# Two-layer trunk: state-space block, attention, squared-ReLU MLPs and layer norms

A Trainium2 kernel in Tile, and a series of changes to it. Each change is traced through the code, then its result is given.

The kernel carries a 512 by 1024 activation through a state-space block, an MLP, attention and a second MLP. Weight tiles other than `w_dt` arrive in the fixed order of the list `stream`: `emit_w` loads each tile from the sync queue and splits it into a high and a low float32r part, and `mm3` adds three matmul products into a PSUM bank. The state-space block loops over eight groups of four heads and four chunks of 128 tokens, while `Filler` interleaves projections of the next group. PSUM is shared as two tags, `mm` and `bg`, of four banks each, and every SBUF tag has a fixed number of slots. Dependencies follow from the reads and writes of each tile, and `add_manual_dep` and `issue_after` add ordering edges on top.

## The inputs

The reference program's inputs, by name, type and shape:

~~~text
x: float32 [1, 512, 1024]
ssm_w_in: float32 [1, 1024, 6176]
ssm_conv_w: float32 [1, 4, 4096]
ssm_conv_b: float32 [1, 4096]
ssm_dt_bias: float32 [1, 32]
ssm_a_log: float32 [1, 32]
ssm_d: float32 [1, 32]
ssm_norm_w: float32 [1, 2048]
ssm_w_out: float32 [1, 2048, 1024]
sb_w_k: float32 [1024, 1024]
sb_w_v: float32 [1024, 1024]
sb_w_q: float32 [1, 1024, 1024]
sb_w_o: float32 [1, 1024, 1024]
mlp_w1: float32 [2, 1024, 4096]
mlp_w2: float32 [2, 4096, 1024]
ln_mix_g: float32 [2, 1024]
ln_mix_b: float32 [2, 1024]
ln_mlp_g: float32 [2, 1024]
ln_mlp_b: float32 [2, 1024]
~~~

## The kernel

This version passes the check below. Parts that the changes do not touch are left out, as marked.

~~~python
from contextlib import ExitStack
import numpy as np
import concourse.bacc as _bacc
import concourse.bass as bass
import concourse.tile as tile
from concourse import bass_utils, mybir
from concourse._compat import with_exitstack
from concourse.masks import make_identity
F32 = mybir.dt.float32
F32R = mybir.dt.float32r
AF = mybir.ActivationFunctionType
ALU = mybir.AluOpType
PSUM = bass.MemoryType.PSUM
P = 128
T = 512
D = 1024
KD = D // P
NT = T // P
DI = 2048
G = 8
H = 32
HP = 64
NS = 128
FF = 4096
AH = 16
ALPHA = (2 * 2) ** 0.25
LN_EPS = 1e-5
RMS_EPS = 1e-5
@with_exitstack
def trunk(ctx: ExitStack, tc: tile.TileContext, io):
    nc = tc.nc
    cp = ctx.enter_context(tc.tile_pool(name="cp", bufs=1))
    ap = ctx.enter_context(tc.tile_pool(name="ap", bufs=5))
    wp = ctx.enter_context(tc.tile_pool(name="wp", bufs=4))
    lp = ctx.enter_context(tc.tile_pool(name="lp", bufs=2))
    ps = ctx.enter_context(tc.tile_pool(name="ps", bufs=4, space=PSUM))
    def psum(tag, shape, name):
        return ps.tile(shape, F32, tag=tag, name=name, bufs=4)
    def act_tile(name, dt=F32, shape=(P, KD, T)):
        return ap.tile(list(shape), dt, tag="act", name=name, bufs=5)
    def act_pair(name):
        return act_tile(name + "h", F32R), act_tile(name + "l", F32R)
    def f(x):
        return x.bitcast(F32)
    nc.scalar.preload_act_table_set("natural_log_exp_and_others")
    mhalf = cp.tile([P, 1], F32, name="mhalf")
    cw = cp.tile([P, 32, 4], F32, name="cw")
    cb_ = cp.tile([P, 32], F32, name="cbias")
    hv = cp.tile([P, 3, H], F32, name="hv")
    nw = cp.tile([P, 16], F32, name="nw")
    ones_r = cp.tile([P, P], F32R, name="ones_r")
    one = f(ones_r)
    nc.vector.memset(one, 1.0)
    warm = psum("bg", [P, 4, P], "warm")
    for _ in range(14):
        nc.tensor.matmul(warm, ones_r, ones_r.unsqueeze(1).to_broadcast([P, 4, P]), start=True, stop=True)
    ident = cp.tile([P, P], F32, name="ident")
    make_identity(nc, ident)
    tri_le = cp.tile([P, P], F32R, name="tri_le")
    nc.gpsimd.affine_select(tri_le, one, pattern=[[1, P]], compare_op=ALU.is_ge, fill=0.0,
                            base=0, channel_multiplier=-1)
    tri_gt = cp.tile([P, P], F32R, name="tri_gt")
    nc.gpsimd.affine_select(tri_gt, one, pattern=[[-1, P]], compare_op=ALU.is_gt, fill=0.0,
                            base=0, channel_multiplier=1)
    none_r = cp.tile([P, P], F32R, name="none_r")
    nc.vector.tensor_scalar(none_r, one, -1.0, None, ALU.mult)
    ntri_ge = cp.tile([P, P], F32R, name="ntri_ge")
    nc.gpsimd.affine_select(ntri_ge, f(none_r), pattern=[[-1, P]], compare_op=ALU.is_ge, fill=0.0,
                            base=0, channel_multiplier=1)
    nc.gpsimd.memset(mhalf, -0.5)
    stream = []
    marks = []
    for g in range(G):
        if g == 0:
# ... lines 75 to 82 left out
    M_ORDER = (0, 4, 1, 5, 2, 6, 3, 7)
    def w1_tile(layer, i):
        return io["w1"][layer, 8 * (i // 8) + M_ORDER[i % 8]]
    def w2_items(layer, q):
        def b(row, n, s):
            return io["w2"][layer, q // 2, n, 4 * (q % 2) + 2 * row + s]
# ... lines 89 to 100 left out
    def mlp_stream(layer):
        for q in range(4):
            for m in range(8):
                stream.append(w1_tile(layer, 8 * q + m))
            for items in w2_items(layer, q).values():
                stream.extend(items)
    marks.append(len(stream))
    mlp_stream(0)
    marks.append(len(stream))
    v_at = (0, 2, 4)
    stream += [io["w_v"][0, j] for j in range(2)] + [io["w_qk"][0, j] for j in range(2)]
    for m in range(KD - 1):
        stream += [io["w_qk"][m + 1, j] for j in range(2)]
        if m in v_at:
            stream += [io["w_v"][v_at.index(m) + 1, j] for j in range(2)]
    alt_o = len(stream) + 3
    stream += [io["w_o"][0, i] for i in range(4)] + [w1_tile(1, 0)]
    stream += [io["w_o"][1, i] for i in range(4)] + [w1_tile(1, 1)]
    marks.append(len(stream))
    mlp_stream(1)
    del stream[marks[2]:marks[2] + 2]
    marks.append(len(stream))
    ready = []
    taken = [0]
    extra = [None, 0, 0, True, 0]
    alt = {}
    sums = {}
    depth = [2]
    def emit_w():
        i = len(ready)
        pool, e = extra[:2]
        if i >= extra[4]:
            pool = None
        use = pool is not None and e > 0 and i % (4 + e) >= 4
        px, b = (pool, e) if use else (wp, 4)
        sfx = "x" if use else ""
        rb = extra[2]
        def fetch(src, tag=None):
            if tag is not None:
                raw = pool.tile([P, 1024], F32, tag=tag, name=f"{tag}{i}", bufs=2)
            elif pool is not None and i % (2 + rb) >= 2:
                raw = pool.tile([P, 1024], F32, tag="rawx", name=f"wr{i}", bufs=rb)
            else:
                raw = wp.tile([P, 1024], F32, tag="raw", name=f"wr{i}", bufs=2)
            nc.sync.dma_start(raw, src)
            return raw
        item = stream[i]
        if not isinstance(item, tuple):
            raw = fetch(item)
        elif item[0] == "t1":
            raw = sums[item[1]] = fetch(item[2], "rawa")
            nc.vector.tensor_sub(raw, raw, fetch(item[3]))
        elif item[0] == "t2":
            raw = fetch(item[2], "rawc")
            nc.vector.tensor_sub(raw, raw, sums[item[1]])
            sums[item[1]] = raw
        else:
            raw = fetch(item[2])
            if item[0] == "t3":
                nc.vector.tensor_sub(raw, sums[item[1]], raw)
            else:
                nc.vector.tensor_sub(raw, raw, sums[item[1]])
        if i in alt:
            hi, lo = alt[i](i)
        else:
            hi = px.tile([P, 1024], F32R, tag="hi" + sfx, name=f"wh{i}", bufs=b)
            lo = px.tile([P, 1024], F32R, tag="lo" + sfx, name=f"wl{i}", bufs=b)
        nc.scalar.copy(hi, raw)
        eng = nc.gpsimd if extra[3] and i % 4 == 1 else nc.vector
        eng.tensor_sub(lo, raw, f(hi))
        ready.append((hi, lo))
    def prefetch(n):
        while len(ready) < min(len(stream), taken[0] + n):
            emit_w()
    def load_w(src):
        i = taken[0]
        assert str(stream[i]) == str(src), (i, stream[i], src)
        prefetch(1 + depth[0])
        taken[0] += 1
        return ready[i]
    def mm3(out, a, b, start, stop, skip=False):
        nc.tensor.matmul(out, a[0], b[0], start=start, stop=False, skip_group_check=skip)
        nc.tensor.matmul(out, a[0], b[1], start=False, stop=False, skip_group_check=skip)
        return nc.tensor.matmul(out, a[1], b[0], start=False, stop=stop, skip_group_check=skip)
    def proj(out, w, r, c0=0, c1=T):
        for _ in proj_steps(out, w, r, c0, c1):
            pass
    def proj_steps(out, w, r, c0=0, c1=T):
        for k in range(KD):
            c = slice(k * P, (k + 1) * P)
            mm3(out[:, c0:c1], (w[0][:, c], w[1][:, c]), (r[0][:, k, c0:c1], r[1][:, k, c0:c1]),
                k == 0, k == KD - 1)
            yield 1.0
    class Filler:
# ... lines 195 to 197 left out
        def add(self, gen):
            self.queue.append(gen)
        def run(self, n):
            self.left += n
            while self.queue and self.left > 0:
                try:
                    self.left -= next(self.queue[0])
                except StopIteration:
                    self.queue.pop(0)
            if not self.queue:
                self.left = 0.0
        def finish(self, gen):
            while gen in self.queue:
                if next(self.queue[0], None) is None:
                    self.queue.pop(0)
        def drain(self):
            for gen in self.queue:
                for _ in gen:
                    pass
            self.queue.clear()
            self.left = 0.0
    def proj_tok(out, w2, r, t, ncol):
        for _ in proj_tok_steps(out, w2, r, t, ncol):
            pass
    def proj_tok_steps(out, w2, r, t, ncol):
        for k in range(KD):
# ... lines 224 to 227 left out
            yield ncol / T
    def tok_out(name, act, srcs, v, first, tags, groups=None, after=None):
        nk = srcs.shape[1]
        for n in range(2):
            pts = [psum(tags[n], [P, T], f"{name}_{n}{t}") for t in range(NT)]
            ws = [None] * nk
            def step(i, t):
                if ws[i] is None:
                    ws[i] = load_w(srcs[n, i])
# ... lines 237 to 272 left out
    class Norm:
        def __init__(self, v, idx, name, final=False):
            self.v, self.idx, self.name, self.final = v, idx, name, final
            self.sums = idx % 2 == 1
            self.rs = lp.tile([P, NT], F32, tag="rs", name=f"{name}_rs", bufs=2)
            if self.sums:
                x = lp.tile([P, NT, 14], F32, tag="sums", name=f"{name}_sums", bufs=1)
                self.sm, self.nm, self.sq = x[:, :, 0:2], x[:, :, 2:3], x[:, :, 4:6]
                self.junk = None
            else:
                self.st = lp.tile([P, NT, 2, 6], F32, tag="st", name=f"{name}_st", bufs=1)
                self.mv = lp.tile([P, NT, 2], F32, tag="mv", name=f"{name}_mv", bufs=1)
            self.hl = None
            self.rows = None
        def load_rows(self, make, width=D):
            self.rows = []
            for c0 in range(0, D, width):
                seg = [c0, c0 + width]
                for j in range(2):
                    r = make(j, c0)
                    nc.scalar.dma_start(r, io["lnrow"][self.idx, j, c0:c0 + width].partition_broadcast(P))
                    seg.append(r)
                self.rows.append(seg)
        def __call__(self, grp):
# ... lines 297 to 312 left out
            nc.gpsimd.tensor_tensor(rs, rs, mhalf.to_broadcast([P, t1 - t0]), op=ALU.pow)
            def shift(t, c0, c1, w):
                vs = v[:, t, c0:c1]
                if self.sums:
                    nc.vector.scalar_tensor_tensor(vs, vs, self.nm[:, t, :], w, ALU.add, ALU.mult)
                else:
                    nc.vector.scalar_tensor_tensor(vs, vs, self.mv[:, t, 0:1], w, ALU.subtract, ALU.mult)
            def scale(t, c0, c1, b):
                vs = v[:, t, c0:c1]
                self.end = nc.vector.scalar_tensor_tensor(vs, vs, self.rs[:, t:t + 1], b, ALU.mult, ALU.add)
# ... lines 323 to 333 left out
            for t in grp:
                for c0, c1, w, b in self.rows:
                    scale(t, c0, c1, b)
        def turn(self, grp):
            if self.final:
                return
            v, nm = self.v, self.name
            t0, t1 = grp[0], grp[-1] + 1
            if self.hl is None:
                self.hl = act_pair(f"{nm}_h")
            hh, hl = self.hl
            w = (t1 - t0) * P
            for mm in range(KD // 2):
                pt = psum("bg", [P, 2, w], f"{nm}_b{mm}{t0}")
                for j in range(2):
                    m = 2 * mm + j
                    for t in grp:
                        nc.tensor.transpose(pt[:, j, (t - t0) * P:(t - t0 + 1) * P], v[:, t, m * P:(m + 1) * P], ident)
                ms = slice(2 * mm, 2 * mm + 2)
                cs = slice(t0 * P, t1 * P)
                nc.scalar.copy(hh[:, ms, cs], pt)
                nc.vector.tensor_sub(hl[:, ms, cs], pt, f(hh[:, ms, cs]))
    PAIRS = [(0, 1), (2, 3)]
# ... lines 357 to 364 left out
    def mlp(layer, ln, nxt, pts):
        v, h_ = ln.v, ln.hl
        W = P * 2
# ... lines 368 to 370 left out
        with tc.tile_pool(name=f"mlp{layer}", bufs=1, reuse_waits="tile") as mp:
            extra[:] = [mp, 2, 0, False, marks[1 + 2 * layer]]
            depth[0] = 4
            def add(row, n, pts, stats=False, js=(0, 1)):
                for j in js:
                    t = rows[row][j]
                    vs = v[:, t, n * T:(n + 1) * T]
                    if (t, n) not in started:
                        started.add((t, n))
                        nc.vector.scalar_tensor_tensor(vs, vs, ALPHA, pts[j], ALU.mult, ALU.add)
                    elif stats:
                        nc.vector.scalar_tensor_tensor(vs, vs, 1.0, pts[j], ALU.mult, ALU.add,
                                                       accum_out=nxt.sm[:, t, n:n + 1])
                    else:
                        nc.vector.tensor_add(vs, pts[j], vs)
            for q in range(4):
                last = q == 3
                R = act_tile(f"r{layer}{q}")
                L = act_tile(f"l{layer}{q}", F32R).rearrange("p (a k) (b t) -> p a (k b) t", a=4, b=2)
                def part(nm):
                    return mp.tile([P, 4, W], F32R, tag=nm, name=f"{nm}{layer}{q}")
                A = {nm: (part("h" + nm), L[:, i] if i < 4 else part("l" + nm))
                     for i, nm in enumerate(("P1", "P5", "P6", "P7", "P2", "P3", "P4"))}
                def evac(m, pt):
                    r = R[:, m, :]
                    nc.scalar.activation(r, pt, AF.Relu)
                    nc.scalar.activation(r, r, AF.Square)
                def prepare(c):
                    ks, k2 = slice(2 * c, 2 * c + 2), slice(4 + 2 * c, 6 + 2 * c)
                    a11, a21, a12, a22 = R[:, ks, cols[1]], R[:, ks, cols[2]], R[:, k2, cols[1]], R[:, k2, cols[2]]
                    s1, s2 = (mp.tile([P, 2, W], F32, tag=nm, name=f"{nm}{layer}{q}{c}") for nm in ("u1", "u2"))
# ... lines 402 to 427 left out
                def bank(tag, nm):
                    return [psum(tag, [P, T], f"{nm}{layer}{q}{j}") for j in range(2)]
                def product(nm, pts, start=True, js=(0, 1), mid=None, ws=None):
                    ah, al = A[nm]
                    ws = {} if ws is None else ws
                    for s in range(2):
                        if s not in ws:
                            ws[s] = load_w(items[nm][s])
                        if s == 1 and mid is not None:
                            mid()
                        for kk in range(2):
                            k, c = 2 * s + kk, slice(kk * T, (kk + 1) * T)
                            for j in js:
                                x = slice(j * P, (j + 1) * P)
                                end = mm3(pts[j], (ah[:, k, x], al[:, k, x]), (ws[s][0][:, c], ws[s][1][:, c]),
                                          start and k == 0, k == 3, skip=True)
                    return ws, end
# ... lines 445 to 450 left out
                X = bank("bg", "X")
                product("P1", X)
                add(1, 0, X)
                Y = bank("bg", "Y")
# ... lines 455 to 463 left out
                Z = bank("mm", "Z")
                product("P4", Z)
                add(2, 0, Z)
                if last:
# ... lines 468 to 472 left out
                    def row1(j):
                        add(1, 1, Y, True, (j,))
                        nxt((rows[1][j],))
                    by_token("P7", X, row2)
                else:
                    product("P7", X, False)
                    add(2, 0, X)
                    add(2, 1, X)
                Z = bank("mm", "V")
                if last and not nxt.final:
                    nxt(rows[2])
                    with tc.issue_after(nxt.end.ins):
                        product("P2", Z)
                        add(1, 0, Z, True)
                        product("P3", Y, False, mid=lambda: nxt.turn(rows[2]))
                        add(1, 1, Y, True)
                        nxt(rows[1])
                        nxt.turn(rows[1])
                    continue
                product("P2", Z)
# ... lines 493 to 495 left out
                else:
                    product("P3", Y, False)
                    add(1, 1, Y)
        extra[:] = [None, 0, 0, False, 0]
        depth[0] = 2
    def ssm(sp, nxt_ln):
        x_h, x_l = act_pair("x_")
        def load_dt():
            raw = wp.tile([P, 1024], F32, tag="raw", name="wdt", bufs=2)[:, :KD * H]
            nc.sync.dma_start(raw, io["w_dt"])
            raw = raw.rearrange("p (k h) -> p k h", k=KD)
            w = [wp.tile([P, 1024], F32R, tag=t, name=f"wdt{t}", bufs=4) for t in ("hi", "lo")]
# ... lines 508 to 529 left out
        CH = [P, NT, H]
        B4 = [P, 2, 4, HP]
        S4 = [P, 4, P]
        def pair(name, shape, tag, bufs):
            return tuple(sp.tile(shape, F32R, tag=tag + s, name=name + s, bufs=bufs) for s in "hl")
        def small(name, dt=F32):
            return sp.tile(CH, dt, name=name)
        def tmp(name):
            return sp.tile([P, T], F32, tag="xt", name=name, bufs=2).rearrange("p (a c h) -> p a c h", a=4, c=NT)
        dt = small("dt")
        da_h = small("da_h", F32R)
        da_l = small("da_l", F32R)
        E = small("E")
        bdec = small("bdec")
        dec_s = small("dec_s")
        def time_steps():
            w = wdt
            pd = psum("mm", [P, T], "pdt")
            proj(pd, w, x_)
            dT = sp.tile([P, T], F32, tag="cacc", name="dT", bufs=3)
            nc.scalar.copy(dT, pd)
            pdt = psum("bg", [P, NT, P], "pdtt")
            for t in range(NT):
                nc.tensor.transpose(pdt[:, t, :], dT[:, t * P:(t + 1) * P], ident)
            t1, t2 = tmp("dtt1"), tmp("dtt2")
            u, e, den, q = t1[:, 0], t1[:, 1], t1[:, 2], t1[:, 3]
            nc.vector.tensor_tensor(u, pdt[:, :, :H], hv[:, 0, :].unsqueeze(1).to_broadcast(CH), op=ALU.add)
            nc.scalar.activation(e, u, AF.Abs)
            nc.scalar.activation(e, e, AF.Exp, scale=-1.0)
            nc.vector.tensor_scalar(den, e, 2.0, None, ALU.add)
            nc.vector.reciprocal(den, den)
            nc.vector.tensor_mul(e, e, den)
            nc.vector.tensor_mul(q, e, e)
            nc.vector.tensor_scalar(den, q, 1.0 / 15.0, None, ALU.mult)
            for n in range(6, 0, -1):
                nc.vector.scalar_tensor_tensor(den, den, 1.0 / (2 * n + 1), q, ALU.add, ALU.mult)
            nc.vector.scalar_tensor_tensor(e, den, 1.0, e, ALU.add, ALU.mult)
            nc.vector.tensor_scalar(u, u, 0.0, None, ALU.max)
            nc.vector.scalar_tensor_tensor(dt, e, 2.0, u, ALU.mult, ALU.add)
            ea = t2[:, 0, 0, :]
            nc.scalar.activation(ea, hv[:, 1, :], AF.Exp)
            da = t2[:, 1]
            nc.vector.scalar_tensor_tensor(da, dt, -1.0, ea.unsqueeze(1).to_broadcast(CH), ALU.mult, ALU.mult)
            nc.vector.tensor_copy(da_h, da)
            nc.vector.tensor_sub(da_l, da, f(da_h))
            pa = psum("bg", CH, "pacs")
            pt_ = psum("bg", CH, "ptot")
            for o, l in ((pa, tri_le), (pt_, ones_r)):
                nc.tensor.matmul(o, l, da_h, start=True, stop=False)
                nc.tensor.matmul(o, l, da_l, start=False, stop=True)
            nc.scalar.activation(E, pa, AF.Exp)
            nc.scalar.activation(bdec, pt_, AF.Exp)
            dd = t2[:, 2]
            nc.scalar.copy(dd, pa)
            nc.vector.tensor_tensor(dd, pt_, dd, op=ALU.subtract)
            nc.scalar.activation(dec_s, dd, AF.Exp)
        batch = {"silu": [], "exp": []}
        def table_order(kind, ins):
            for other in batch["exp" if kind == "silu" else "silu"]:
                tc.add_manual_dep(ins.ins, other.ins.name,
                                  mybir.DependencyInfo(mybir.DependencyClass.NoSync, mybir.DependencyReason.DATA),
                                  reason="activation table order")
            batch[kind].append(ins)
        def conv(pt, ch, name):
            acc = sp.tile([P, T], F32, tag="cacc", name=f"ca_{name}", bufs=3)
# ... lines 595 to 600 left out
        def v4(t):
            return t.rearrange("p c (h d) -> p c h d", h=4)
        def v3(t):
            return t.rearrange("p (h d) -> p h d", h=4)
        class Group:
            def __init__(self, g):
                self.g = g
        def in_bc(q, j):
            g, nm = q.g, "BC"[j]
            w = load_w(io["w_bc"][g, j])
            pt = psum("mm", [P, T], f"p{nm}{g}")
            yield from proj_steps(pt, w, x_)
            acc = conv(pt, 16 + 8 * j + g, f"{nm}{g}")
            hl = pair(f"{nm}{g}", [P, T], nm, 1 + j)
            nc.vector.tensor_copy(hl[0], acc)
            nc.vector.tensor_sub(hl[1], acc, f(hl[0]))
            if j == 1:
                q.C = hl
                return
            q.B = hl
            pt = psum("bg", [P, NT, P], f"pbt{g}")
            for c in range(NT - 1):
                nc.tensor.transpose(pt[:, c, :], acc[:, c * P:(c + 1) * P], ident)
            q.bt = pair(f"bt{g}", [P, NT - 1, P], "bt", 1)
            nc.scalar.copy(q.bt[0], pt[:, :NT - 1, :])
            nc.vector.tensor_sub(q.bt[1], pt[:, :NT - 1, :], f(q.bt[0]))
        def in_x(q, j):
            g = q.g
            if j == 0:
                q.xs = []
            w = load_w(io["w_x"][2 * g + j])
            pt = psum("mm", [P, T], f"px{g}{j}")
            yield from proj_steps(pt, w, x_)
            q.xs.append(conv(pt, 2 * g + j, f"x{g}{j}"))
        def in_xt(q):
            g = q.g
            q.xd = sp.tile([P, NT, 4, 2, HP], F32R, tag="xd", name=f"xd{g}", bufs=1)
            q.xe = pair(f"xe{g}", [P, NT - 1, 256], "xe", 1)
            q.dx = sp.tile([P, NT, 256], F32, tag="dx", name=f"dx{g}", bufs=1)
            hs = slice(4 * g, 4 * g + 4)
            for cc in range(2):
# ... lines 642 to 649 left out
                xt = sp.tile([P, T], F32, tag="xt", name=f"xt{g}{cc}", bufs=2).rearrange("p (c d) -> p c d", c=2)
# ... lines 651 to 659 left out
        def in_z(q):
# ... lines 661 to 663 left out
            for j in range(2):
                w = load_w(io["w_z"][g, j])
                for tp in range(2):
                    for i in range(2):
                        ts_ = slice((2 * tp + i) * P, (2 * tp + i + 1) * P)
                        for k in range(4):
                            kk = 4 * j + k
                            c = slice(k * 256, (k + 1) * 256)
                            mm3(pts[tp][:, i, :], (x_h[:, kk, ts_], x_l[:, kk, ts_]), (w[0][:, c], w[1][:, c]),
                                i == 0 and kk == 0, kk == KD - 1, skip=True)
                            yield 0.5
            for tp in range(2):
                sz = sp.tile([P, 2, 256], F32, tag="sz", name=f"sz{g}{tp}", bufs=2)
                table_order("silu", nc.scalar.activation(sz, pts[tp], AF.Silu))
                q.sz.append(sz)
        def decays(q, cs=range(NT)):
            g = q.g
            hs = slice(4 * g, 4 * g + 4)
            if cs[0] == 0:
                q.dec = []
            for c in cs:
                nm = f"{g}_{c}"
                dm = pair(f"dm{nm}", S4, "dm", 1)
                for o, i in zip(dm, (da_h, da_l)):
                    nc.gpsimd.affine_select(o, f(i[:, c, hs]).unsqueeze(2).to_broadcast(S4), pattern=[[0, 4], [1, P]],
                                            compare_op=ALU.is_ge, fill=0.0, base=0, channel_multiplier=-1)
                pseg = psum("bg", S4, f"sg{nm}")
                nc.tensor.matmul(pseg, tri_gt, dm[0], start=True, stop=False)
                nc.tensor.matmul(pseg, tri_gt, dm[1], start=False, stop=True)
                dec = sp.tile(S4, F32, tag="dec", name=f"dec{nm}", bufs=4)
                table_order("exp", nc.scalar.activation(dec, pseg, AF.Exp))
                q.dec.append(dec)
        def scores(q):
            g = q.g
            pcb = psum("bg", [P, NT, P], f"cb{g}")
            for c in range(NT):
                cs = slice(c * P, (c + 1) * P)
                mm3(pcb[:, c, :], (q.B[0][:, cs], q.B[1][:, cs]), (q.C[0][:, cs], q.C[1][:, cs]), True, True)
            q.cbm = sp.tile([P, NT, P], F32, tag="cbm", name=f"cbm{g}", bufs=1)
            nc.scalar.copy(q.cbm, pcb)
            nc.gpsimd.affine_select(q.cbm, q.cbm, pattern=[[0, NT], [1, P]], compare_op=ALU.is_ge, fill=0.0,
                                    base=0, channel_multiplier=-1)
            q.pr = [None] * NT
            q.W = [None] * NT
        def front(q, c):
            g = q.g
            hs = slice(4 * g, 4 * g + 4)
            nm = f"{g}_{c}"
            dec = q.dec[c]
            eng = nc.gpsimd if c == 3 else nc.vector
            eng.tensor_tensor(dec, dec, q.cbm[:, c, :].unsqueeze(1).to_broadcast(S4), op=ALU.mult)
            W = q.W[c] = pair(f"W{nm}", S4, "W", 2)
            nc.scalar.copy(W[0], dec)
            nc.vector.tensor_sub(W[1], dec, f(W[0]))
            if c < NT - 1:
                pst = psum("bg", [P, 256], f"st{nm}")
                mm3(pst, (q.bt[0][:, c, :], q.bt[1][:, c, :]), (q.xe[0][:, c, :], q.xe[1][:, c, :]), True, True)
                if c == 0:
                    q.prev = sp.tile([P, 256], F32, tag="prev", name=f"pv{nm}", bufs=1)
                    nc.vector.tensor_copy(q.prev, pst)
                else:
                    nc.gpsimd.tensor_tensor(v3(q.prev), v3(q.prev),
                                            bdec[:, c, hs].unsqueeze(2).to_broadcast([P, 4, HP]), op=ALU.mult)
                    nc.vector.tensor_add(q.prev, pst, q.prev)
                nprev = q.prev
                pr = q.pr[c + 1] = pair(f"pr{nm}", [P, 256], "pr", 2)
                nc.scalar.copy(pr[0], nprev)
                nc.vector.tensor_sub(pr[1], nprev, f(pr[0]))
        def back(q, c):
            g = q.g
            hs = slice(4 * g, 4 * g + 4)
            cs = slice(c * P, (c + 1) * P)
            nm = f"{g}_{c}"
            if c == 0:
                q.yg = sp.tile([P, NT, 256], F32, tag="yg", name=f"yg{g}", bufs=1)
                q.ss = sp.tile([P, NT], F32, tag="ss", name=f"ss{g}", bufs=2)
            W, pr = q.W[c], q.pr[c]
            yc = q.yg[:, c, :]
            if c > 0:
                po = psum("bg", [P, 256], f"po{nm}")
                mm3(po, (q.C[0][:, cs], q.C[1][:, cs]), pr, True, True)
                nc.vector.tensor_tensor(v3(yc), v3(po), E[:, c, hs].unsqueeze(2).to_broadcast([P, 4, HP]), op=ALU.mult)
                nc.gpsimd.tensor_add(yc, yc, q.dx[:, c, :])
            py = psum("bg", [P, 4, 2, HP], f"py{nm}")
            for h in range(4):
                xh = q.xd[:, c, h, :, :].rearrange("p s d -> p (s d)")
                ph = py[:, h, :, :].rearrange("p s d -> p (s d)")
                nc.tensor.matmul(ph, W[0][:, h, :], xh, start=True, stop=False)
                nc.tensor.matmul(py[:, h, 0, :], W[1][:, h, :], q.xd[:, c, h, 0, :], start=False, stop=True)
            yl = sp.tile([P, 256], F32, tag="yl", name=f"yl{nm}", bufs=1)
            nc.scalar.copy(v3(yl), py[:, :, 1, :])
            nc.gpsimd.tensor_add(yc, yl, yc if c > 0 else q.dx[:, c, :])
            nc.vector.tensor_tensor(v3(yc), py[:, :, 0, :], v3(yc), op=ALU.add)
# ... lines 757 to 761 left out
        def finish(q, parts=1):
            g, yg = q.g, q.yg
            n = NT // parts
            for i in range(parts):
                cs = range(i * n, i * n + n)
                ss = q.ss[:, i * n:i * n + n]
                nc.gpsimd.tensor_scalar(ss, ss, 1.0 / 256.0, RMS_EPS, ALU.mult, ALU.add)
                nc.gpsimd.tensor_tensor(ss, ss, mhalf.to_broadcast([P, n]), op=ALU.pow)
                for c in cs:
                    nc.vector.tensor_scalar(yg[:, c, :], yg[:, c, :], q.ss[:, c:c + 1], None, ALU.mult)
                for j in range(2):
                    kt = 2 * g + j
                    pt = psum("bg", [P, n * P], f"pyt{g}{j}{i}")
                    for ci, c in enumerate(cs):
                        nc.tensor.transpose(pt[:, ci * P:(ci + 1) * P], yg[:, c, j * P:(j + 1) * P], ident)
                    ts_ = slice(i * n * P, (i + 1) * n * P)
                    oh, ol = yT[0][:, kt % 8, ts_], yT[1][:, kt % 8, ts_]
                    nc.scalar.activation(oh, pt, AF.Copy, scale=nw[:, kt:kt + 1])
                    nc.vector.scalar_tensor_tensor(ol, pt, nw[:, kt:kt + 1], f(oh), ALU.mult, ALU.subtract)
        fill = Filler()
        def run(gen):
            for _ in gen:
                pass
        cur = Group(0)
        time_steps()
        run(in_bc(cur, 0))
        run(in_bc(cur, 1))
        run(in_x(cur, 0))
        run(in_x(cur, 1))
        decays(cur)
        in_xt(cur)
        v = None
        for g in range(G):
            if g % 4 == 0:
                yT = act_pair(f"yT{g}")
            nxt = Group(g + 1) if g + 1 < G else None
            q = cur
            if nxt:
                fill.add(in_bc(nxt, 0))
                fill.add(in_bc(nxt, 1))
            fill.add(in_z(q))
            if nxt:
                fill.add(in_x(nxt, 0))
                fill.add(in_x(nxt, 1))
            scores(q)
            fill.run(4)
            front(q, 0)
            fill.run(5)
            front(q, 1)
            fill.run(5)
            back(q, 0)
            fill.run(4)
            front(q, 2)
            fill.run(4)
            back(q, 1)
            fill.run(4)
            front(q, 3)
            fill.run(4)
            back(q, 2)
            fill.run(4)
            back(q, 3)
            fill.drain()
            if nxt:
                in_xt(nxt)
# ... lines 826 to 830 left out
            if g == G - 1:
                def in_xd(i):
                    x = sp.tile([P, 2, 1024], F32R, tag="xd", name=f"wx{i}", bufs=1)
                    return x[:, 0, :], x[:, 1, :]
                def in_yd(i):
                    return tuple(sp.tile([P, 1024], F32R, tag=t, name=f"w{t}{i}", bufs=1) for t in ("dx", "yg"))
                alt[marks[0] - 4] = in_xd
                alt[marks[0] - 3] = in_yd
            if g % 4 == 3:
                half = g // 4
                if half == 0:
                    v = act_tile("v", F32, (P, NT, D))
                    nc.sync.dma_start(v, io["x"].rearrange("(t p) d -> p t d", p=P))
                    nxt_ln.v = v
                else:
                    nxt_ln.load_rows(lambda j, c0: sp.tile(S4, F32, tag="dec", name=f"lnr{j}{c0}", bufs=4)
                                     .rearrange("p a c -> p (a c)"), T)
                yt = yT
                tok_out(f"so{half}", lambda k, t: tuple(y[:, k, t * P:(t + 1) * P] for y in yt),
                        io["w_so"][half], v, half == 0, ("mm", "mm"),
                        PAIRS if half else None, nxt_ln if half else None)
            cur = nxt
    def attention(ln, nxt):
        v, h_ = ln.v, ln.hl
        qn = [512, 384, 256, 128]
        units = [(m, hd, b) for m in range(KD) for hd in range(2) for b in range(3)]
        blocks = [(2, 3), (1,), (0,)]
        with tc.tile_pool(name="att", bufs=2, reuse_waits="tile") as at:
# ... lines 859 to 862 left out
            def pair(name, shape, tag, bufs):
                return tuple(at.tile(shape, F32R, tag=tag + s, name=name + s, bufs=bufs) for s in "hl")
            def v_alloc(pp):
                vp[pp] = at.tile([P, NT, 2, 4, 64], F32R, tag="vp", name=f"vp{pp}", bufs=2)
                return [load_w(io["w_v"][pp, j]) for j in range(2)]
            def vp_w(i):
                x = at.tile([P, 2, 1024], F32R, tag="vp", name=f"wvp{i}", bufs=2)
                return x[:, 0, :], x[:, 1, :]
            def qk_w(i):
                return tuple(at.tile([P, 1024], F32R, tag=n + "2", name=f"w{n}{i}", bufs=2) for n in "qk")
# ... lines 873 to 883 left out
            def qk_evac(m, j, pt):
                nm = "qk"[j]
                a, b = slice(0, 64), slice(64, 128)
                x = at.tile([P, 2, T], F32R, tag=nm + "2", name=f"{nm}{m}", bufs=2)
# ... lines 888 to 907 left out
            def w_out(n, i):
                if (n, i) not in w_o:
                    w_o[n, i] = load_w(io["w_o"][n, i])
                return w_o[n, i]
            def ao_steps(pts, n, tt, ks, first, last):
                for k in ks:
                    w, c = w_out(n, k // 2), slice((k % 2) * T, (k % 2 + 1) * T)
                    for j, t in enumerate(tt):
# ... lines 916 to 918 left out
                        yield 1.0
            def ao(*args):
                for _ in ao_steps(*args):
                    pass
            def ao_early(tt):
                pts = [psum("mm", [P, T], f"ao{t}") for t in tt]
                yield from ao_steps(pts, 0, tt, range(6), 0, 5)
                for j, t in enumerate(tt):
                    vs = v[:, t, 0:T]
                    nc.vector.scalar_tensor_tensor(vs, vs, ALPHA, pts[j], ALU.mult, ALU.add)
            def ao_evac(pts, n, tt):
                for j, t in enumerate(tt):
                    vs = v[:, t, n * T:(n + 1) * T]
                    if n == 0:
                        nc.vector.tensor_add(vs, pts[j], vs)
                    else:
                        nc.vector.scalar_tensor_tensor(vs, vs, ALPHA, pts[j], ALU.mult, ALU.add)
                    nc.vector.bn_stats(nxt.st[:, t, n, :], vs)
            def ao_late(tt, turn):
                p0, p1 = ([psum(("mm", "bg")[n], [P, T], f"al{n}{t}") for t in tt] for n in range(2))
                if turn is None:
                    units_end = pin[0]
                    ao(p0, 0, tt, (6,), 6, 7)
                    w_1.append(load_w(w1_tile(1, 0)))
                    pin[0] = units_end
                with tc.issue_after(pin[0]):
                    if turn is None:
                        ao(p1, 1, tt, range(7), 0, 7)
                        ao(p0, 0, tt, (7,), 6, 7)
                    else:
                        ao(p0, 0, tt, (6, 7), 6, 7)
                    ao_evac(p0, 0, tt)
                    if turn is not None:
                        ao(p1, 1, tt, range(7), 0, 7)
                        w_1.append(load_w(w1_tile(1, 1)))
                        nxt.turn(turn)
                    ao(p1, 1, tt, (7,), 0, 7)
                    ao_evac(p1, 1, tt)
                    nxt(tt)
            def z_stage(u):
                m, hd, b = u
                nm = f"{m}{hd}{b}"
                n = sum(qn[j] for j in blocks[b])
                z = psum("bg", [P, n], f"z{nm}")
                off = 0
                (q, ql), (k, _) = qk[m, 0], qk[m, 1]
# ... lines 965 to 975 left out
                e4 = at.tile([P, T], F32, tag="u", name=f"u{nm}", bufs=2)
# ... lines 977 to 988 left out
            def w_stage(u):
                m, hd, b = u
                nm = f"{m}{hd}{b}"
                z, s = st[u]
                n = z.shape[1]
                sa, sb = st[m, hd, 0][1], st[m, hd, min(b, 1)][1]
                off = 0
                for j in blocks[b]:
                    zj = z[:, off:off + qn[j]]
                    own = [x[:, off:off + qn[j]] for x in s]
                    off += qn[j]
                    terms = []
                    if j == 2:
                        terms = [(P, [x[:, 2 * P:3 * P] for x in sa])]
                    elif j < 2:
                        terms = [((2 - j) * P, [x.rearrange("p (a c) -> p a c", c=P)[:, 0::3, :] for x in sa])]
                    if j == 0:
                        terms.append((P, sb))
                    for c0, tt in terms:
                        for x in tt:
                            nc.tensor.matmul(zj[:, c0:], none_r, x, start=False, stop=False, skip_group_check=True)
                    for i, x in enumerate(own):
                        nc.tensor.matmul(zj, ntri_ge, x, start=False, stop=i == 1, skip_group_check=True)
                w = at.tile([P, T], F32, tag="wf", name=f"wf{nm}", bufs=2)[:, :n]
                nc.scalar.activation(w, z, AF.Exp)
                ws = pair(f"w{nm}", [P, T], "w", 2)
                ws = tuple(x[:, :n] for x in ws)
                nc.scalar.activation(ws[0], z, AF.Exp)
                nc.vector.tensor_sub(ws[1], w, f(ws[0]))
                st[u] = (z, s, ws)
            def pv_stage(u):
# ... lines 1020 to 1030 left out
                if b == 2:
                    r, c = slice(64 * hd, 64 * hd + 64), slice(64 - 64 * hd, 128 - 64 * hd)
                    if hd == 0:
                        st[m] = at.tile([P, T], F32, tag="os", name=f"os{m}", bufs=2)
# ... lines 1035 to 1042 left out
            ident_r = at.tile([P, P], F32R, name="ident_r", bufs=1)
            nc.gpsimd.tensor_copy(ident_r, ident)
            hide = at.tile([P, P], F32R, name="hide", bufs=1)
            nc.gpsimd.memset(f(hide), -1e38)
            nc.gpsimd.affine_select(hide, f(hide), pattern=[[-1, P]], compare_op=ALU.is_ge, fill=0.0,
                                    base=0, channel_multiplier=1)
            qlz = [at.tile([P, 2, T], F32R, name=f"qlz{i}", bufs=1) for i in range(2)]
            for x in qlz:
                nc.gpsimd.memset(f(x[64:128, 0, :]), 0.0)
                nc.gpsimd.memset(f(x[0:64, 1, :]), 0.0)
            w_o, wv_of, w_1, pin = {}, {}, [], [None]
            alt[alt_o] = lambda i: vp_w(i)
            alt[alt_o + 1] = alt[alt_o + 6] = lambda i: qk_w(i)
            wv = v_alloc(0)
            wqk = [load_w(io["w_qk"][0, j]) for j in range(2)]
            pts = [psum("mm", [P, T], f"p{'qk'[j]}0") for j in range(2)]
            for c in range(2):
                for _ in v_half(0, wv, c):
# ... lines 1061 to 1068 left out
            for s in range(len(units) + 3):
                if s < len(units):
                    m, hd, b = units[s]
                    if hd == 0 and b == 0:
                        if m + 1 < KD:
                            fill.drain()
                            fill.add(qk_proj(m + 1, 0))
                            qk_last = qk_proj(m + 1, 1)
                            fill.add(qk_last)
                            if m < KD - 2:
                                fill.add(v_proj(m // 2 + 1, m % 2))
                            step = (24.0 if m < KD - 2 else 16.0) / 18.0
                        else:
                            fill.finish(qk_last)
                    z_stage(units[s])
                fill.run(step)
                if 0 <= s - 2 < len(units):
                    w_stage(units[s - 2])
                fill.run(step)
                if s >= 3:
                    pv_stage(units[s - 3])
                fill.run(step)
                if s - 3 == 6 * (KD - 2) - 1:
                    for tt in PAIRS:
                        fill.add(ao_early(tt))
            fill.drain()
            nxt.load_rows(lambda j, c0: at.tile([P, T], F32, tag=("u", "wf")[j], name=f"lnr{j}{c0}", bufs=2), T)
            ao_late(PAIRS[0], None)
            ao_late(PAIRS[1], PAIRS[0])
            nxt.turn(PAIRS[1])
            pts = mlp_first(1, nxt, w_1)
        extra[:] = [None, 0, 0, False, 0]
        return pts
    lns = [Norm(None, i, f"ln{i}", i == 3) for i in range(2)]
    with tc.tile_pool(name="ssd", bufs=1, reuse_waits="tile") as sp:
        ssm(sp, lns[0])
    lns[1].v = lns[0].v
    mlp(0, lns[0], lns[1], mlp_first(0, lns[0], []))
# ... lines 1107 to 1109 left out
def _mtiles(w, kt=KD):
    k, m = w.shape
    return np.ascontiguousarray(w.reshape(k // P, P, m // P, P).transpose(2, 1, 0, 3))
# ... lines 1113 to 1145 left out
def kernel(**inputs):
# ... lines 1147 to 1149 left out
    for n, v in arrs.items():
        io[n] = nc.dram_tensor(n, v.shape, mybir.dt.from_np(v.dtype), kind="ExternalInput").ap()
    io["out"] = nc.dram_tensor("out", (T, D), F32, kind="ExternalOutput").ap()
# ... lines 1153 to 1158 left out
~~~

## The check

Each version is built for the chip and then run in the instruction-level simulator with its race detector on. The run must end, and the outputs must be finite and agree with the reference within bounds. A version can fail by a data race (a PSUM bank conflict among them), a semaphore race, a deadlock, NaN or inf, wrong values, a read of memory that it has not written, or a refusal by the build. The simulator fills memory that was never written with NaN and refuses most reads of bytes that still belong to an earlier tile. Tile gives a tile its slot at its first write; tiles of one tag take their slots in the order in which the code first writes them, while other ready work may be reordered; a deadlock over slots is found when the kernel is built.

## Change 1, to the kernel above

~~~diff
--- before.py
+++ after.py
@@ -34,6 +34,7 @@
     wp = ctx.enter_context(tc.tile_pool(name="wp", bufs=4))
     lp = ctx.enter_context(tc.tile_pool(name="lp", bufs=2))
     ps = ctx.enter_context(tc.tile_pool(name="ps", bufs=4, space=PSUM))
+    dp = ctx.enter_context(tc.tile_pool(name="dp", bufs=1, space=bass.MemoryType.DRAM))
     def psum(tag, shape, name):
         return ps.tile(shape, F32, tag=tag, name=name, bufs=4)
     def act_tile(name, dt=F32, shape=(P, KD, T)):
@@ -59,9 +60,6 @@
     tri_le = cp.tile([P, P], F32R, name="tri_le")
     nc.gpsimd.affine_select(tri_le, one, pattern=[[1, P]], compare_op=ALU.is_ge, fill=0.0,
                             base=0, channel_multiplier=-1)
-    tri_gt = cp.tile([P, P], F32R, name="tri_gt")
-    nc.gpsimd.affine_select(tri_gt, one, pattern=[[-1, P]], compare_op=ALU.is_gt, fill=0.0,
-                            base=0, channel_multiplier=1)
     none_r = cp.tile([P, P], F32R, name="none_r")
     nc.vector.tensor_scalar(none_r, one, -1.0, None, ALU.mult)
     ntri_ge = cp.tile([P, P], F32R, name="ntri_ge")
@@ -542,6 +540,8 @@
         E = small("E")
         bdec = small("bdec")
         dec_s = small("dec_s")
+        ncs = small("ncs")
+        cs_rows = dp.tile([NT, H, P], F32, name="cs_rows")
         def time_steps():
             w = wdt
             pd = psum("mm", [P, T], "pdt")
@@ -577,6 +577,13 @@
             for o, l in ((pa, tri_le), (pt_, ones_r)):
                 nc.tensor.matmul(o, l, da_h, start=True, stop=False)
                 nc.tensor.matmul(o, l, da_l, start=False, stop=True)
+            pr = psum("mm", [P, P], "pcsr")
+            for i, x in enumerate((da_h, da_l)):
+                nc.tensor.matmul(pr, x.rearrange("p c h -> p (c h)"), tri_le, start=i == 0, stop=i == 1)
+            rows = sp.tile([P, P], F32, name="csr")
+            nc.scalar.copy(rows, pr)
+            nc.sync.dma_start(cs_rows.rearrange("c h t -> (c h) t"), rows)
+            nc.scalar.activation(ncs, pa, AF.Copy, scale=-1.0)
             nc.scalar.activation(E, pa, AF.Exp)
             nc.scalar.activation(bdec, pt_, AF.Exp)
             dd = t2[:, 2]
@@ -676,23 +683,22 @@
                 sz = sp.tile([P, 2, 256], F32, tag="sz", name=f"sz{g}{tp}", bufs=2)
                 table_order("silu", nc.scalar.activation(sz, pts[tp], AF.Silu))
                 q.sz.append(sz)
-        def decays(q, cs=range(NT)):
+        def spread(q, c):
             g = q.g
-            hs = slice(4 * g, 4 * g + 4)
-            if cs[0] == 0:
+            if c == 0:
                 q.dec = []
-            for c in cs:
-                nm = f"{g}_{c}"
-                dm = pair(f"dm{nm}", S4, "dm", 1)
-                for o, i in zip(dm, (da_h, da_l)):
-                    nc.gpsimd.affine_select(o, f(i[:, c, hs]).unsqueeze(2).to_broadcast(S4), pattern=[[0, 4], [1, P]],
-                                            compare_op=ALU.is_ge, fill=0.0, base=0, channel_multiplier=-1)
-                pseg = psum("bg", S4, f"sg{nm}")
-                nc.tensor.matmul(pseg, tri_gt, dm[0], start=True, stop=False)
-                nc.tensor.matmul(pseg, tri_gt, dm[1], start=False, stop=True)
-                dec = sp.tile(S4, F32, tag="dec", name=f"dec{nm}", bufs=4)
-                table_order("exp", nc.scalar.activation(dec, pseg, AF.Exp))
-                q.dec.append(dec)
+            dec = sp.tile(S4, F32, tag="dec", name=f"dec{g}_{c}", bufs=6)
+            nc.sync.dma_start(dec.rearrange("p h t -> p (h t)"),
+                              cs_rows[c, 4 * g:4 * g + 4, :].rearrange("h t -> (h t)").partition_broadcast(P))
+            nc.gpsimd.affine_select(dec, dec, pattern=[[0, 4], [1, P]], compare_op=ALU.is_ge, fill=-1e30,
+                                    base=0, channel_multiplier=-1)
+            q.dec.append(dec)
+        def decays(q):
+            for c, dec in enumerate(q.dec):
+                for h in range(4):
+                    i = 4 * q.g + h
+                    table_order("exp", nc.scalar.activation(dec[:, h, :], dec[:, h, :], AF.Exp,
+                                                            bias=ncs[:, c, i:i + 1]))
         def scores(q):
             g = q.g
             pcb = psum("bg", [P, NT, P], f"cb{g}")
@@ -701,8 +707,6 @@
                 mm3(pcb[:, c, :], (q.B[0][:, cs], q.B[1][:, cs]), (q.C[0][:, cs], q.C[1][:, cs]), True, True)
             q.cbm = sp.tile([P, NT, P], F32, tag="cbm", name=f"cbm{g}", bufs=1)
             nc.scalar.copy(q.cbm, pcb)
-            nc.gpsimd.affine_select(q.cbm, q.cbm, pattern=[[0, NT], [1, P]], compare_op=ALU.is_ge, fill=0.0,
-                                    base=0, channel_multiplier=-1)
             q.pr = [None] * NT
             q.W = [None] * NT
         def front(q, c):
@@ -710,8 +714,7 @@
             hs = slice(4 * g, 4 * g + 4)
             nm = f"{g}_{c}"
             dec = q.dec[c]
-            eng = nc.gpsimd if c == 3 else nc.vector
-            eng.tensor_tensor(dec, dec, q.cbm[:, c, :].unsqueeze(1).to_broadcast(S4), op=ALU.mult)
+            nc.vector.tensor_tensor(dec, dec, q.cbm[:, c, :].unsqueeze(1).to_broadcast(S4), op=ALU.mult)
             W = q.W[c] = pair(f"W{nm}", S4, "W", 2)
             nc.scalar.copy(W[0], dec)
             nc.vector.tensor_sub(W[1], dec, f(W[0]))
@@ -788,6 +791,8 @@
         run(in_bc(cur, 1))
         run(in_x(cur, 0))
         run(in_x(cur, 1))
+        for c in range(NT):
+            spread(cur, c)
         decays(cur)
         in_xt(cur)
         v = None
@@ -803,19 +808,23 @@
             if nxt:
                 fill.add(in_x(nxt, 0))
                 fill.add(in_x(nxt, 1))
+            def first(c):
+                front(q, c)
+                if nxt:
+                    spread(nxt, c)
             scores(q)
             fill.run(4)
-            front(q, 0)
+            first(0)
             fill.run(5)
-            front(q, 1)
+            first(1)
             fill.run(5)
             back(q, 0)
             fill.run(4)
-            front(q, 2)
+            first(2)
             fill.run(4)
             back(q, 1)
             fill.run(4)
-            front(q, 3)
+            first(3)
             fill.run(4)
             back(q, 2)
             fill.run(4)
@@ -843,7 +852,7 @@
                     nc.sync.dma_start(v, io["x"].rearrange("(t p) d -> p t d", p=P))
                     nxt_ln.v = v
                 else:
-                    nxt_ln.load_rows(lambda j, c0: sp.tile(S4, F32, tag="dec", name=f"lnr{j}{c0}", bufs=4)
+                    nxt_ln.load_rows(lambda j, c0: sp.tile(S4, F32, tag="dec", name=f"lnr{j}{c0}", bufs=6)
                                      .rearrange("p a c -> p (a c)"), T)
                 yt = yT
                 tok_out(f"so{half}", lambda k, t: tuple(y[:, k, t * P:(t + 1) * P] for y in yt),
~~~

The change replaces the masked matmul for the decay with running sums written to `cs_rows`, loaded into a six-slot `dec` ring by `spread` one group ahead, and drops `tri_gt` and the `cbm` mask. Two things are to be checked: whether each `dec` slot is reused only after `front` has finished with its earlier tile, and whether the `-1e30` fill makes every masked entry zero after `Exp`.

Each `dec` tile is written by `spread`, exponentiated in place by `decays`, and last read in `front`, which multiplies it and splits it into `W[0]` and `W[1]`. `first(c)` calls `front(q, c)` before `spread(nxt, c)`. With `bufs=6`, `spread(nxt, 0)` and `spread(nxt, 1)` take the two slots outside the current group's four. `spread(nxt, 2)` and `spread(nxt, 3)` take those of chunks 0 and 1, whose last readers are in `front` calls already written. The four `lnr` tiles come after `front(q, 3)` of the last group. Every slot wait is for earlier work, so no circle forms.

The `affine_select` keeps entries with t - p >= 0 and writes `-1e30` elsewhere. The bias, minus the running sum at p, is negligible beside 1e30, and the Trainium skill's page "ScalarE: Activation LUTs" puts exp at about 0 far negative. Kept exponents are sums of `da`, which is `-dt` times a positive rate, so apart from rounding they do not exceed 0. Zero times the unmasked, finite `cbm` is zero, so the mask moves into `dec`.

Verdict: it passes the check.

Result: the version passed the check.

## Change 2, to the kernel above

~~~diff
--- before.py
+++ after.py
@@ -34,6 +34,7 @@
     wp = ctx.enter_context(tc.tile_pool(name="wp", bufs=4))
     lp = ctx.enter_context(tc.tile_pool(name="lp", bufs=2))
     ps = ctx.enter_context(tc.tile_pool(name="ps", bufs=4, space=PSUM))
+    dp = ctx.enter_context(tc.tile_pool(name="dp", bufs=1, space=bass.MemoryType.DRAM))
     def psum(tag, shape, name):
         return ps.tile(shape, F32, tag=tag, name=name, bufs=4)
     def act_tile(name, dt=F32, shape=(P, KD, T)):
@@ -542,6 +543,8 @@
         E = small("E")
         bdec = small("bdec")
         dec_s = small("dec_s")
+        ncs = small("ncs")
+        cs_rows = dp.tile([NT, H, P], F32, name="cs_rows")
         def time_steps():
             w = wdt
             pd = psum("mm", [P, T], "pdt")
@@ -577,6 +580,13 @@
             for o, l in ((pa, tri_le), (pt_, ones_r)):
                 nc.tensor.matmul(o, l, da_h, start=True, stop=False)
                 nc.tensor.matmul(o, l, da_l, start=False, stop=True)
+            pr = psum("mm", [P, P], "pcsr")
+            for i, x in enumerate((da_h, da_l)):
+                nc.tensor.matmul(pr, x.rearrange("p c h -> p (c h)"), tri_le, start=i == 0, stop=i == 1)
+            rows = sp.tile([P, P], F32, name="csr")
+            nc.scalar.copy(rows, pr)
+            nc.sync.dma_start(cs_rows.rearrange("c h t -> (c h) t"), rows)
+            nc.scalar.activation(ncs, pa, AF.Copy, scale=-1.0)
             nc.scalar.activation(E, pa, AF.Exp)
             nc.scalar.activation(bdec, pt_, AF.Exp)
             dd = t2[:, 2]
@@ -682,16 +692,13 @@
             if cs[0] == 0:
                 q.dec = []
             for c in cs:
-                nm = f"{g}_{c}"
-                dm = pair(f"dm{nm}", S4, "dm", 1)
-                for o, i in zip(dm, (da_h, da_l)):
-                    nc.gpsimd.affine_select(o, f(i[:, c, hs]).unsqueeze(2).to_broadcast(S4), pattern=[[0, 4], [1, P]],
-                                            compare_op=ALU.is_ge, fill=0.0, base=0, channel_multiplier=-1)
-                pseg = psum("bg", S4, f"sg{nm}")
-                nc.tensor.matmul(pseg, tri_gt, dm[0], start=True, stop=False)
-                nc.tensor.matmul(pseg, tri_gt, dm[1], start=False, stop=True)
-                dec = sp.tile(S4, F32, tag="dec", name=f"dec{nm}", bufs=4)
-                table_order("exp", nc.scalar.activation(dec, pseg, AF.Exp))
+                dec = sp.tile(S4, F32, tag="dec", name=f"dec{g}_{c}", bufs=4)
+                nc.sync.dma_start(dec.rearrange("p h t -> p (h t)"),
+                                  cs_rows[c, hs, :].rearrange("h t -> (h t)").partition_broadcast(P))
+                for h in range(4):
+                    i = 4 * g + h
+                    table_order("exp", nc.scalar.activation(dec[:, h, :], dec[:, h, :], AF.Exp,
+                                                            bias=ncs[:, c, i:i + 1]))
                 q.dec.append(dec)
         def scores(q):
             g = q.g
@@ -700,9 +707,7 @@
                 cs = slice(c * P, (c + 1) * P)
                 mm3(pcb[:, c, :], (q.B[0][:, cs], q.B[1][:, cs]), (q.C[0][:, cs], q.C[1][:, cs]), True, True)
             q.cbm = sp.tile([P, NT, P], F32, tag="cbm", name=f"cbm{g}", bufs=1)
-            nc.scalar.copy(q.cbm, pcb)
-            nc.gpsimd.affine_select(q.cbm, q.cbm, pattern=[[0, NT], [1, P]], compare_op=ALU.is_ge, fill=0.0,
-                                    base=0, channel_multiplier=-1)
+            nc.vector.tensor_tensor(q.cbm, pcb, f(tri_le).unsqueeze(1).to_broadcast([P, NT, P]), op=ALU.mult)
             q.pr = [None] * NT
             q.W = [None] * NT
         def front(q, c):
@@ -710,8 +715,8 @@
             hs = slice(4 * g, 4 * g + 4)
             nm = f"{g}_{c}"
             dec = q.dec[c]
-            eng = nc.gpsimd if c == 3 else nc.vector
-            eng.tensor_tensor(dec, dec, q.cbm[:, c, :].unsqueeze(1).to_broadcast(S4), op=ALU.mult)
+            nc.vector.scalar_tensor_tensor(dec, dec, 1.0, q.cbm[:, c, :].unsqueeze(1).to_broadcast(S4),
+                                           ALU.min, ALU.mult)
             W = q.W[c] = pair(f"W{nm}", S4, "W", 2)
             nc.scalar.copy(W[0], dec)
             nc.vector.tensor_sub(W[1], dec, f(W[0]))
~~~

The change builds `dec` from running sums broadcast out of `cs_rows` with `ncs` as the `Exp` bias, masks `cbm` by `tri_le`, and clamps `dec` at 1.0 in `front`. Two things are to be checked: whether entries above the mask, which `Exp` may make very large, become finite before multiplying `cbm`, and whether each `cs_rows` read follows its write and selects the right rows.

The DMA broadcasts `cs_rows[c, hs, :]`, so `dec` at partition p and column t holds the running sum through t. `Exp` adds `ncs`, minus the running sum through p, and no line masks `dec` between the two. For t < p the exponent is the sum of up to 127 terms `dt * ea`, all positive. An fp32 exponential overflows above about 88.7, which a mean term of 0.70 reaches. Softplus of zero alone is 0.69, and no printed line bounds `dt` or `ea`.

The entries with p far above t can therefore become inf in the in-place write of `dec` by `Exp`. The `ALU.min` with 1.0 stands in `front`, after that write. It would give 1.0, and the zero of the masked `cbm` would remove it, so the final values would not be harmed; the check still counts the inf.

The write of `cs_rows` in `time_steps` precedes `decays(cur)`, and both touch one tracked tile. Row 32c + 4g + h is read through `hs` with bias column `4 * g + h`, so the rows match. The inf decides.

Verdict: it produces NaN or inf.

Result: the version produced NaN or inf.

~~~text
NonfiniteError: dt.float32@dec1_2_931_set+256:[[512, 128], [1, 128]]_acted has 23 nonfinite elements, 0.140380859375%
~~~

## Change 3, to the kernel above

~~~diff
--- before.py
+++ after.py
@@ -34,6 +34,7 @@
     wp = ctx.enter_context(tc.tile_pool(name="wp", bufs=4))
     lp = ctx.enter_context(tc.tile_pool(name="lp", bufs=2))
     ps = ctx.enter_context(tc.tile_pool(name="ps", bufs=4, space=PSUM))
+    dp = ctx.enter_context(tc.tile_pool(name="dp", bufs=1, space=bass.MemoryType.DRAM))
     def psum(tag, shape, name):
         return ps.tile(shape, F32, tag=tag, name=name, bufs=4)
     def act_tile(name, dt=F32, shape=(P, KD, T)):
@@ -542,6 +543,8 @@
         E = small("E")
         bdec = small("bdec")
         dec_s = small("dec_s")
+        ncs = small("ncs")
+        cs_rows = dp.tile([NT, H, P], F32, name="cs_rows")
         def time_steps():
             w = wdt
             pd = psum("mm", [P, T], "pdt")
@@ -577,6 +580,13 @@
             for o, l in ((pa, tri_le), (pt_, ones_r)):
                 nc.tensor.matmul(o, l, da_h, start=True, stop=False)
                 nc.tensor.matmul(o, l, da_l, start=False, stop=True)
+            pr = psum("mm", [P, P], "pcsr")
+            for i, x in enumerate((da_h, da_l)):
+                nc.tensor.matmul(pr, x.rearrange("p c h -> p (c h)"), tri_le, start=i == 0, stop=i == 1)
+            rows = sp.tile([P, P], F32, name="csr")
+            nc.scalar.copy(rows, pr)
+            nc.sync.dma_start(cs_rows.rearrange("c h t -> (c h) t"), rows)
+            nc.scalar.activation(ncs, pa, AF.Copy, scale=-1.0)
             nc.scalar.activation(E, pa, AF.Exp)
             nc.scalar.activation(bdec, pt_, AF.Exp)
             dd = t2[:, 2]
@@ -682,16 +692,15 @@
             if cs[0] == 0:
                 q.dec = []
             for c in cs:
-                nm = f"{g}_{c}"
-                dm = pair(f"dm{nm}", S4, "dm", 1)
-                for o, i in zip(dm, (da_h, da_l)):
-                    nc.gpsimd.affine_select(o, f(i[:, c, hs]).unsqueeze(2).to_broadcast(S4), pattern=[[0, 4], [1, P]],
-                                            compare_op=ALU.is_ge, fill=0.0, base=0, channel_multiplier=-1)
-                pseg = psum("bg", S4, f"sg{nm}")
-                nc.tensor.matmul(pseg, tri_gt, dm[0], start=True, stop=False)
-                nc.tensor.matmul(pseg, tri_gt, dm[1], start=False, stop=True)
-                dec = sp.tile(S4, F32, tag="dec", name=f"dec{nm}", bufs=4)
-                table_order("exp", nc.scalar.activation(dec, pseg, AF.Exp))
+                dec = sp.tile(S4, F32, tag="dec", name=f"dec{g}_{c}", bufs=4)
+                nc.sync.dma_start(dec.rearrange("p h t -> p (h t)"),
+                                  cs_rows[c, hs, :].rearrange("h t -> (h t)").partition_broadcast(P))
+                nc.gpsimd.affine_select(dec, dec, pattern=[[0, 4], [1, P]], compare_op=ALU.is_ge, fill=-1e30,
+                                        base=0, channel_multiplier=-1)
+                for h in range(4):
+                    i = 4 * g + h
+                    table_order("exp", nc.scalar.activation(dec[:, h, :], dec[:, h, :], AF.Exp,
+                                                            bias=ncs[:, c, i:i + 1]))
                 q.dec.append(dec)
         def scores(q):
             g = q.g
@@ -701,8 +710,6 @@
                 mm3(pcb[:, c, :], (q.B[0][:, cs], q.B[1][:, cs]), (q.C[0][:, cs], q.C[1][:, cs]), True, True)
             q.cbm = sp.tile([P, NT, P], F32, tag="cbm", name=f"cbm{g}", bufs=1)
             nc.scalar.copy(q.cbm, pcb)
-            nc.gpsimd.affine_select(q.cbm, q.cbm, pattern=[[0, NT], [1, P]], compare_op=ALU.is_ge, fill=0.0,
-                                    base=0, channel_multiplier=-1)
             q.pr = [None] * NT
             q.W = [None] * NT
         def front(q, c):
@@ -710,8 +717,7 @@
             hs = slice(4 * g, 4 * g + 4)
             nm = f"{g}_{c}"
             dec = q.dec[c]
-            eng = nc.gpsimd if c == 3 else nc.vector
-            eng.tensor_tensor(dec, dec, q.cbm[:, c, :].unsqueeze(1).to_broadcast(S4), op=ALU.mult)
+            nc.vector.tensor_tensor(dec, dec, q.cbm[:, c, :].unsqueeze(1).to_broadcast(S4), op=ALU.mult)
             W = q.W[c] = pair(f"W{nm}", S4, "W", 2)
             nc.scalar.copy(W[0], dec)
             nc.vector.tensor_sub(W[1], dec, f(W[0]))
~~~

The change builds `dec` from running sums broadcast out of `cs_rows`, fills the masked part with `-1e30` before `Exp` with bias `ncs`, and removes the mask on `cbm`. Two things are to be checked: whether every masked entry of `dec` is zero when it meets the unmasked `cbm`, and whether `cs_rows` and `ncs` hold the same running sum for each chunk and head.

Inside the loop over `cs`, `affine_select` stands between the load of `dec` and its four `Exp` calls, and all touch the same tile, so the dependencies keep that order. It keeps t - p >= 0 and writes `-1e30` where t < p. Adding `ncs` leaves the value near -1e30, whose exponential is 0. `front` multiplies that 0 by a finite sum in `cbm` and gets 0. For kept entries the exponent is the sum of the non-positive `da` from p + 1 to t, so the result stays finite. The mask on `cbm` has no work left.

`pa` uses `tri_le` as the stationary operand, so its row j is the sum of `da` over p <= j. `pr` uses `da` as the stationary operand and `tri_le` as the moving one, so its row 32c + h, column t, is the sum over p <= t. Both add `da_h` and `da_l`. The 4 x 32 rows fill 128 partitions and go to `cs_rows` in that order; `hs` and `i = 4 * g + h` pick the same chunk and head. The load depends on the write through the tile.

Verdict: it passes the check.

Result: the version passed the check.
